# A change to a kernel

A Trainium2 kernel in raw Bass. Each change is traced through the code before it is run; then its result is given, and at the end why.

## The inputs

From the reference program:

~~~python
D_MODEL = 1024
BATCH = 1
SEQ = 512
DEPTH = 1
CHUNK = 64
N_META = 16
LN_EPS = 1e-5
RMS_EPS = 1e-6
HG_HEADS = 8
HG_DK = 128
HG_DV = D_MODEL // HG_HEADS
HG_K_WIDTH = HG_HEADS * HG_DK
HG_V_WIDTH = HG_HEADS * HG_DV
LRU_WIDTH = D_MODEL
LRU_BLOCKS = 8
LRU_BLOCK = LRU_WIDTH // LRU_BLOCKS
CONV_W = 4
LRU_C = 8.0
SPLIT_SIZES = (HG_K_WIDTH, HG_K_WIDTH, HG_V_WIDTH, HG_V_WIDTH, LRU_WIDTH, LRU_WIDTH, D_MODEL, D_MODEL)
IN_COLS = 2 * HG_K_WIDTH + 2 * HG_V_WIDTH + 2 * LRU_WIDTH + 2 * D_MODEL
N_EXPERTS = 64
TOP_K = 6
D_EXPERT = 256
D_SHARED = 256
ROUTED_SCALE = 2.5
EXPERT_BLOCK = 128
DEEPNORM_ALPHA = (2.0 * DEPTH) ** 0.25
DEEPNORM_BETA = (8.0 * DEPTH) ** -0.25
kernel_name = 'hybrid_hgrn2_rglru_moe_block'
~~~

The reference program's inputs, by name, type and shape:

~~~text
x: float32 [1, 512, 1024]
meta_tokens: float32 [16, 1024]
ln_in_g: float32 [1024]
ln_in_b: float32 [1024]
w_in: float32 [1, 1024, 8192]
b_in: float32 [1, 8192]
hg_lb_logits: float32 [2, 1024]
hg_norm_g: float32 [1, 128]
conv_w: float32 [1, 4, 1024]
conv_b: float32 [1, 1024]
lru_wa: float32 [1, 8, 128, 128]
lru_ba: float32 [1, 1024]
lru_wx: float32 [1, 8, 128, 128]
lru_bx: float32 [1, 1024]
lru_lambda: float32 [1, 1024]
w_out: float32 [1, 1024, 1024]
ln1_g: float32 [1, 1024]
ln1_b: float32 [1, 1024]
router_w: float32 [1, 1024, 64]
router_bias: float32 [1, 64]
we_gate: float32 [1, 64, 1024, 256]
we_up: float32 [1, 64, 1024, 256]
we_down: float32 [1, 64, 256, 1024]
ws_gate: float32 [1, 1024, 256]
ws_up: float32 [1, 1024, 256]
ws_down: float32 [1, 256, 1024]
ln2_g: float32 [1, 1024]
ln2_b: float32 [1, 1024]
~~~

## The kernel

This version passes the check below. Parts that the changes do not touch are left out, as marked.

~~~python
from contextlib import ExitStack
import numpy as np
import concourse.bass as bass
from concourse import mybir
P = 128
D = 1024
KB = D // P
META = 16
T = 512
TA = META + T
TT = T // P
HEADS = 8
# ... lines 13 to 18 left out
CHUNK = 64
SUB = 16
NSUB = CHUNK // SUB
NCH = T // CHUNK
CONV_W = 4
E = 64
TOP_K = 6
F = 256
SLOTS = 64
EXTRA = T * TOP_K // SLOTS
ITEMS = E + EXTRA
QUAD = 4
# ... lines 31 to 37 stand in the diff
ROUTED_SCALE = 2.5
GELU_A, GELU_B = 0.044715, 2.0 * 0.7978845608028654
# ... lines 40 to 47 left out
I32 = mybir.dt.int32
AX = mybir.AxisListType.X
class Steps:
    def __init__(self, eng, sem, base=0):
        self.eng, self.sem, self.base, self.n = eng, sem, base, 0
    def __call__(self, ins):
        self.n += 1
        ins.then_inc(self.sem, 1)
        self.eng.wait_ge(self.sem, self.base + self.n)
    def add(self, ins):
        self.n += 1
        ins.then_inc(self.sem, 1)
    def sync(self):
        self.eng.wait_ge(self.sem, self.base + self.n)
def program(nc, a, out, stop=9, dbg=None):
    with ExitStack() as whole:
        sems = {}
        def sem(name):
            if name not in sems:
                sems[name] = whole.enter_context(nc.semaphore(name))
            return sems[name]
        top = [(nc.sbuf_base + 63) // 64 * 64]
        def sb(name, shape, dt=F32, at=None):
            size = int(np.prod(shape[1:])) * (2 if dt == BF16 else 4)
            if at is None:
                at = top[0]
                top[0] += (size + 63) // 64 * 64
                assert top[0] <= nc.sbuf_usable_end, (name, top[0])
            return nc.alloc_sbuf_tensor_at(name, shape, dt, offset=at)
        pair = [whole.enter_context(nc.psum_tensor(f"pair{i}", [P, 1024], F32)) for i in range(4)]
        banks = [pair[i // 2][:, (i % 2) * 512:(i % 2) * 512 + 512] for i in range(8)]
        mem = {}
        mem["ident"] = sb("ident", [P, P])
# ... lines 81 to 104 stand in the diff
        experts(nc, a, sem, sb, banks, pair, mem, stop, dbg)
        if stop <= 4:
            dump(nc, sem, dbg, mem["acc"][:, :, :])
            return
        top[0] = phase
        output_norm(nc, a, sem, sb, mem, out)
# ... lines 111 to 132 stand in the diff
    g_row = sb("g_row", [P, D], at=low_end + 4 * T * 4)
    b_row = sb("b_row", [P, D], at=low_end + 6 * T * 4)
# ... lines 135 to 139 left out
    def split_hi(act, j, n):
        act.wait_ge(sem(f"w_here_{n // 2}"), 16 * j + 16)
        act.activation(w[:, n % PARTS, 0], w_raw[:, n // 2, n % 2], ACT.Copy).then_inc(sem("w_hi_ready"), 1)
    def split_lo(pool, j, n):
        pool.wait_ge(sem("w_hi_ready"), GROUPS * j + n + 1)
        pool.tensor_tensor(w[:, n % PARTS, 1], w_raw[:, n // 2, n % 2], w[:, n % PARTS, 0].bitcast(F32),
                           ALU.subtract).then_inc(sem("w_lo_ready"), 1)
# ... lines 147 to 149 left out
    both = top[0]
    with nc.Block() as block:
# ... lines 152 to 161 left out
        def _(sp):
            for t in range(TT):
                sp.dma_start(xin[:, t], a["x"][t * P:(t + 1) * P]).then_inc(x_here[t], 16)
            sp.dma_start(xin[0:META, TT], a["meta"]).then_inc(x_here[TT], 16)
            sp.dma_start(ident[:], a["ident"]).then_inc(consts, 16)
            sp.dma_start(cols[:, 0:2], a["norm_cols"]).then_inc(consts, 16)
# ... lines 168 to 176 left out
        def _(v):
# ... lines 178 to 203 left out
        def _(act):
# ... lines 205 to 209 left out
            for k in range(KB):
# ... lines 211 to 213 left out
                act.activation(h[k % 4][:], banks[k % 4][:, 0:T], ACT.Identity, scale=cols[:, 0, k:k + 1],
                               bias=cols[:, 1, k:k + 1]).then_inc(sem("h_ready"), 1)
# ... lines 216 to 218 left out
        def _(pe):
            pe.wait_ge(consts, 64)
            pe.wait_ge(xn_ready, TT + 1)
            for k in range(KB):
                if k >= 4:
                    pe.wait_ge(sem("h_ready"), k - 3)
                for t in range(TT):
                    last = pe.transpose(banks[k % 4][:, t * P:(t + 1) * P], acc[:, t, k::KB], ident[:])
                last.then_inc(tr_ready, 1)
            for k in range(KB):
                last = pe.transpose(banks[4][:, k * META:(k + 1) * META], xin[0:META, TT, k::KB],
                                    ident[0:META, 0:META])
            last.then_inc(tr_ready, 1)
        @block.gpsimd
        def _(pool):
            for n in range(PARTS):
                split_lo(pool, 0, n)
    if stop <= 1:
        dump(nc, sem, dbg, acc[:, :, :])
        return
    top[0] = both
    low[0] = raw_at
    with nc.Block() as block:
# ... lines 242 to 251 left out
        eb = sb_low("eb", [P, T])
        q_in = sb_low("q_in", [P, T])
        q_st = sb_low("q_st", [P, T])
# ... lines 255 to 279 stand in the diff
        B4, B7 = banks[6], banks[7]
        B5, B6 = banks[4], banks[5]
# ... lines 282 to 288 left out
        def _(sp):
# ... lines 290 to 304 left out
        def _(pe):
            for name in ("o_taken", "ri_taken", "l_taken", "hg_taken", "lru_taken"):
                pe.sem_inc(sem(name), 1)
            with pe.Fori(0, HEADS // 2) as r:
                for s in range(2):
                    j = 2 * r + s
                    def project(bank, g, meta_at=None, after=None):
# ... lines 312 to 317 left out
                        if meta_at is not None:
                            if after:
                                pe.wait_ge(sem(after), j + 1)
# ... lines 321 to 395 left out
        def _(act):
# ... lines 397 to 428 left out
                    act.wait_ge(pe_sem["x_done"], j + 1)
# ... lines 430 to 465 left out
        def _(v):
# ... lines 467 to 495 left out
            with v.Fori(0, HEADS // 2) as r:
                for s in range(2):
# ... lines 498 to 508 left out
                    mid = b4[:, :, :, SUB // 2 - 1:SUB // 2]
# ... lines 510 to 538 left out
                    for i in range(3):
                        ins = v.scalar_tensor_tensor(xc[:], xr[:, i:i + TA], c(C_W0 + i), xc[:], ALU.mult, ALU.add)
# ... lines 541 to 556 left out
                    for n in range(1, NCH):
                        ins = v.scalar_tensor_tensor(S[:, n], S[:, n - 1], eb[:, n * CHUNK - 1:n * CHUNK],
# ... lines 559 to 568 left out
                    v.tensor_tensor(pp[:], pp[:], u[:], ALU.mult).then_inc(sem("u2_ready"), 1)
# ... lines 570 to 591 left out
        def _(pool):
            gst = Steps(pool, sem("pool_step"))
            pool.wait_ge(sem("rows_here"), 32)
            for t in range(TT // 2, TT):
                residual(pool, gst, t)
            pool.sem_inc(sem("residual_done"), 1)
            with pool.Fori(0, HEADS) as j:
                for n in range(PARTS, GROUPS):
                    split_lo(pool, j, n)
                for n in range(PARTS):
                    split_lo(pool, j + 1, n)
    if stop <= 2:
        dump(nc, sem, dbg, merged[:, :, :])
# ... lines 605 to 613 stand in the diff
    rw = sb("rw", [P, KB, E])
# ... lines 615 to 621 stand in the diff
    before = sb("before", [P, P])
    before2 = sb("before2", [P, P])
    onehot = sb("onehot", [P, ITEMS])
# ... lines 625 to 630 stand in the diff
        def _(sp):
            sp.dma_start(g1[:], a["norm_rows"][2:3].broadcast_to([P, D])).then_inc(sem("ln1_here"), 16)
# ... lines 633 to 645 stand in the diff
                pe.wait_ge(sem("mix_taken"), t - 1)
                for n in range(2):
                    for j in range(HEADS):
                        last = project_out(pe, mem, banks, t, n, j)
                last.then_inc(sem("mix_done"), 1)
            for t in range(TT):
                pe.wait_ge(sem("h1_ready"), t + 1)
# ... lines 653 to 658 left out
        def _(v):
            st = Steps(v, sem("ln1_step"))
            def normed(t):
# ... lines 662 to 665 left out
                v.tensor_tensor(acc[:, t], acc[:, t], b1[:], ALU.add).then_inc(sem("h1_ready"), 1)
# ... lines 667 to 677 left out
            v.wait_ge(sem("ln1_here"), 32)
            for t in range(TT):
# ... lines 680 to 691 stand in the diff
                act.wait_ge(sem("var1_ready"), t + 1)
                act.activation(rs[:, t, 1:2], rs[:, t, 0:1], ACT.Sqrt).then_inc(sem("std1_ready"), 1)
# ... lines 694 to 707 stand in the diff
    above = sb("above", [P, TT, E])
    tie = sb("tie", [P, TT, E])
# ... lines 710 to 722 left out
    q2 = sb("q2", [1, 16])
    with nc.Block() as block:
# ... lines 725 to 735 stand in the diff
                                     start=(k == 0), stop=(k == KB - 1))
            last.then_inc(sem("logits_done"), 1)
# ... lines 738 to 782 left out
        def _(act):
            act.wait_ge(sem("logits_done"), 1)
            act.activation(sc[:].rearrange("p t e -> p (t e)"), R[:, 0:TT * E], ACT.Sigmoid).then_inc(sem("scores_ready"), 1)
            for j in range(2):
                act.wait_ge(sem("shared_up_done"), j + 1)
                act.activation(aT[:, j], banks[2 + j][:, :], ACT.Silu).then_inc(sem("silu_ready"), 1)
            act.wait_ge(sem("pwT_done"), 1)
            act.activation(pwT[:].rearrange("p t c -> p (t c)"), PO[:, :], ACT.Copy).then_inc(sem("pwT_ready"), 1)
        @block.vector
# ... lines 792 to 798 stand in the diff
                st.add(v.max(top8[:, t], bs[:, t]))
# ... lines 800 to 823 left out
            v.tensor_reduce(cnt[:, 1:2], tmp[:], AX, ALU.add).then_inc(sem("further_ready"), 1)
            for j in range(2):
                v.wait_ge(sem("silu_ready"), j + 1)
                v.wait_ge(sem("shared_up_done"), j + 3)
                v.tensor_tensor(aT[:, j], aT[:, j], banks[4 + j][:, :], ALU.mult).then_inc(sem("a_shared_ready"), 1)
# ... lines 829 to 832 left out
            st(v.tensor_scalar(d2[:], d1[:], cnt[:, 1:2], None, ALU.is_lt))
# ... lines 834 to 839 stand in the diff
                 .then_inc(sem("shared_taken"), 1)
            st.add(v.memset(mem["slot_of"][:, ITEMS:], -FAR))
# ... lines 842 to 848 stand in the diff
                if n < 2:
                    st(v.tensor_tensor(left[n + 1], left[n], w3[:, :, :, n], ALU.subtract))
            st.add(v.tensor_copy(mem["expert_of"][:], SM[0:1, 0:ITEMS]))
# ... lines 852 to 855 left out
            st(v.tensor_copy(mem["quads"][:], q2[:, 14:15]))
    if stop <= 3:
# ... lines 858 to 1149 stand in the diff
    b2 = sb("b2", [P, D])
# ... lines 1151 to 1153 left out
    with nc.Block() as block:
        @block.sync
        def _(sp):
            sp.dma_start(g2[:], a["norm_rows"][4:5].broadcast_to([P, D])).then_inc(sem("ln2_here"), 16)
            sp.dma_start(b2[:], a["norm_rows"][5:6].broadcast_to([P, D])).then_inc(sem("ln2_here"), 16)
            for t in range(TT):
                sp.wait_ge(sem("out_ready"), t + 1)
                sp.dma_start(out[t * P:(t + 1) * P], acc[:, t]).then_inc(sem("stored"), 16)
            sp.wait_ge(sem("stored"), 16 * TT)
        @block.scalar
        def _(act):
            for t in range(TT):
                act.wait_ge(sem("var2_ready"), t + 1)
                act.activation(rs[:, t, 1:2], rs[:, t, 0:1], ACT.Sqrt).then_inc(sem("std2_ready"), 1)
        @block.vector
        def _(v):
# ... lines 1170 to 1176 left out
            for t in range(TT):
# ... lines 1178 to 1184 left out
                v.tensor_tensor(acc[:, t], acc[:, t], b2[:], ALU.add).then_inc(sem("out_ready"), 1)
def dump(nc, sem, dbg, ap):
    with nc.Block() as block:
        @block.sync
        def _(sp):
            sp.dma_start(dbg, ap).then_inc(sem("dumped"), 16)
            sp.wait_ge(sem("dumped"), 16)
def layout(i):
# ... lines 1193 to 1224 left out
    w["before"] = (n[:, None] < n[None]).astype(np.float32)
    w["before2"] = w["before"] * (n[:, None] // E == n[None] // E).astype(np.float32)
# ... lines 1227 to 1233 stand in the diff
def kernel(**inputs):
# ... lines 1235 to 1244 left out
~~~

## The check

Each version is built for the chip and then run in the instruction-level simulator with its race detector on. The run must end, and the outputs must be finite and agree with the reference within bounds. A version can fail by a data race, a semaphore race, a deadlock, NaN or inf, wrong values, a read of memory that it has not written, or a refusal by the build. The simulator fills memory that was never written with NaN and refuses most reads of bytes that still belong to an earlier tile.

## Change 1, to the kernel above

~~~diff
--- before.py
+++ after.py
@@ -31,7 +31,10 @@
 QUADS_MAX = ITEMS // QUAD
 CHUNK_W = 2048
 CHUNKS = 3
-RAW = 6
+PAIR = 2
+RING = CHUNKS * QUAD
+TAB = 5
+MERGED_CHUNK = 4
 FAR = 4096.0
 ALPHA = 2.0 ** 0.25
 LN_EPS, RMS_EPS = 1e-5, 1e-6
@@ -81,24 +84,23 @@
         mem["ones"] = sb("ones", [P, P])
         mem["acc"] = sb("acc", [P, TT, D])
         raw_at = top[0]
-        mem["raw"] = sb("raw", [P, RAW, CHUNK_W])
-        mem["merged"] = sb("merged", [P, HEADS, T], at=raw_at + (RAW - 2) * CHUNK_W * 4)
-        persist = top[0]
-        mem["x_hi"] = sb("x_hi", [P, TT, KB, P], F32R)
-        mem["x_lo"] = sb("x_lo", [P, TT, KB, P], F32R)
+        mem["raw"] = sb("raw", [P, RING, CHUNK_W])
+        mem["merged"] = sb("merged", [P, HEADS, T], at=raw_at + MERGED_CHUNK * CHUNK_W * 4)
+        ring_end = top[0]
         mem["slot_of"] = sb("slot_of", [P, ITEMS + QUAD, TT])
-        mem["weight_of"] = sb("weight_of", [P, ITEMS, TT, 3], BF16)
+        mem["table"] = sb("table", [P, ITEMS + QUAD, TT, TAB], BF16)
         mem["expert_of"] = sb("expert_of", [1, ITEMS], I32)
         mem["quads"] = sb("quads", [1, 1], I32)
         mem["iota"] = sb("iota", [P, SLOTS])
         phase = top[0]
+        mem["h1_rows"] = nc.dram_tensor("h1_rows", (T, D), F32, kind="Internal").ap()
         mem["w_raw"] = sb("w_raw", [P, PAIRS, 2, D])
         after_w = top[0]
-        front(nc, a, sem, sb, banks, mem, stop, dbg, top, raw_at, persist, phase, after_w)
+        front(nc, a, sem, sb, banks, mem, stop, dbg, top, raw_at, ring_end, phase, after_w)
         if stop <= 2:
             return
         top[0] = after_w
-        out_and_route(nc, a, sem, sb, banks, pair, mem, stop, dbg)
+        out_and_route(nc, a, sem, sb, banks, pair, mem, stop, dbg, top, phase)
         if stop <= 3:
             return
         top[0] = phase
@@ -111,22 +113,28 @@
 def project_out(pe, mem, banks, t, n, j):
     return pe.matmul(banks[2 * (t % 2) + n][:, :], mem["merged"][:, j, t * P:(t + 1) * P],
                      mem["w_raw"][:, j // 2, j % 2, n * 512:(n + 1) * 512], start=(j == 0), stop=(j == HEADS - 1))
-def front(nc, a, sem, sb, banks, mem, stop, dbg, top, raw_at, persist, phase, after_w):
+def front(nc, a, sem, sb, banks, mem, stop, dbg, top, raw_at, ring_end, phase, after_w):
     ident, ones, acc, merged, w_raw = (mem[n] for n in ("ident", "ones", "acc", "merged", "w_raw"))
-    low, low_end = [raw_at], raw_at + (RAW - 2) * CHUNK_W * 4
+    low, low_end = [raw_at], raw_at + MERGED_CHUNK * CHUNK_W * 4
     def sb_low(name, shape):
         at = low[0]
         low[0] += int(np.prod(shape[1:])) * 4
         assert low[0] <= low_end
         return sb(name, shape, at=at)
-    top[0] = persist
+    top[0] = raw_at + (MERGED_CHUNK + 2) * CHUNK_W * 4
     hT = [sb(f"hT{n}", [P, KB, T], F32R) for n in range(2)]
     hTm = sb("hTm", [P, KB, META])
     par = [sb(f"par{s}", [P, NCOL]) for s in range(2)]
     lw = [sb(f"lw{s}", [P, 2, P]) for s in range(2)]
     cols = sb("cols", [P, 2, KB])
     cmask = sb("cmask", [P, CHUNK])
-    assert top[0] <= phase
+    mid, mid_end = [top[0]], phase
+    def sb_mid(name, shape):
+        at = mid[0]
+        mid[0] += (int(np.prod(shape[1:])) * 4 + 63) // 64 * 64
+        assert mid[0] <= mid_end, (name, mid, mid_end)
+        return sb(name, shape, at=at)
+    assert top[0] <= ring_end
     top[0] = after_w
     w = sb("w_parts", [P, PARTS, 2, D], F32R)
     reset = sb("reset", [P, TA])
@@ -255,25 +263,25 @@
         k_in = sb_low("k_in", [P, NSUB, NCH, CHUNK])
         k_st = sb("k_st", [P, TA])
         kT = sb("kT", [P, TT, P])
-        kTm = sb("kTm", [META, P])
+        kTm = sb_mid("kTm", [META, P])
         vt = sb("vt", [P, TT, P])
-        vm = sb("vm", [META, P])
-        sc = sb("sc", [P, TT, CHUNK])
+        vm = sb_mid("vm", [META, P])
+        sc = sb_low("sc", [P, TT, CHUNK])
         S = sb_low("S", [P, NCH, P])
         o2 = sb("o2", [P, T])
         vT = o2
-        vTm = sb("vTm", [P, META])
+        vTm = sb_mid("vTm", [P, META])
         rms = sb("rms", [P, T])
         y = sb("y", [P, T])
-        xr = sb("xr", [P, CONV_W - 1 + TA])
-        xc = sb("xc", [P, TA])
-        rr = sb("rr", [P, TA])
-        ii = sb("ii", [P, TA])
-        la = sb("la", [P, TA])
-        pp = sb("pp", [P, TA])
-        u = sb("u", [P, TA])
-        gx = sb("gx", [P, T])
-        gt = sb("gt", [P, T])
+        xr = sb_mid("xr", [P, CONV_W - 1 + TA])
+        xc = sb_mid("xc", [P, TA])
+        rr = sb_mid("rr", [P, TA])
+        ii = sb_mid("ii", [P, TA])
+        la = sb_mid("la", [P, TA])
+        pp = sb_mid("pp", [P, TA])
+        u = sb_mid("u", [P, TA])
+        gx = sb_mid("gx", [P, T])
+        gt = sb_mid("gt", [P, T])
         sg = [sb(f"sg{i}", [P, T]) for i in range(3)]
         eps = sb("eps", [P, 1])
         BF_, BQ_, BV_, BX_ = banks[0], banks[1], banks[2], banks[3]
@@ -605,9 +613,11 @@
 def load_chunk(sp, a, raw, sem, slot, expert, c):
     src = a["w_gate_up"][expert, :, c] if c < 2 else a["w_down"][expert]
     return sp.dma_start(raw[:, slot], src).then_inc(sem(f"raw_here_{slot}"), 16)
-def out_and_route(nc, a, sem, sb, banks, pair, mem, stop, dbg):
+def ring_slot(u, c):
+    return CHUNKS * u + c
+def out_and_route(nc, a, sem, sb, banks, pair, mem, stop, dbg, top, phase):
     ident, ones, acc, merged, raw = (mem[n] for n in ("ident", "ones", "acc", "merged", "raw"))
-    x_hi, x_lo = mem["x_hi"], mem["x_lo"]
+    h1_rows = mem["h1_rows"]
     g1 = sb("g1", [P, D])
     b1 = sb("b1", [P, D])
     h1T = sb("h1T", [P, KB, T])
@@ -615,7 +625,6 @@
     rbias = sb("rbias", [P, E])
     ws_gu = sb("ws_gu", [P, KB, 2 * F])
     ws_dn = sb("ws_dn", [P, 2, D])
-    aT = sb("aT", [P, 2, T])
     stats = sb("stats1", [P, TT, 2, 6])
     mv = sb("mv1", [P, TT, 2])
     rs = sb("rs1", [P, TT, 2])
@@ -625,6 +634,7 @@
     steps64 = sb("steps64", [P, 12])
     steps4 = sb("steps4", [P, 12])
     e_col = sb("e_col", [P, 1])
+    tok = sb("tok", [P, TT, 2])
     iota = mem["iota"]
     with nc.Block() as block:
         @block.sync
@@ -633,13 +643,18 @@
             sp.dma_start(b1[:], a["norm_rows"][3:4].broadcast_to([P, D])).then_inc(sem("ln1_here"), 16)
             for t, n in ((rw, "router_w"), (rbias, "router_bias"), (before, "before"), (before2, "before2"),
                          (steps64, "steps64"), (steps4, "steps4"), (e_col, "e_col"), (iota, "iota"),
-                         (onehot, "onehot")):
+                         (onehot, "onehot"), (tok, "tok")):
                 src = a[n].broadcast_to([P, E]) if n == "router_bias" else a[n]
                 sp.dma_start(t[:], src).then_inc(sem("route_here"), 16)
             sp.dma_start(ws_gu[:], a["ws_gate_up"]).then_inc(sem("shared_here"), 16)
             sp.dma_start(ws_dn[:], a["ws_down"]).then_inc(sem("shared_here"), 16)
-            for n in range(RAW - 2):
-                load_chunk(sp, a, raw, sem, n, n // CHUNKS, n % CHUNKS)
+            for t in range(TT):
+                for c in range(CHUNKS):
+                    if ring_slot(t, c) not in (MERGED_CHUNK, MERGED_CHUNK + 1):
+                        load_chunk(sp, a, raw, sem, ring_slot(t, c), t, c)
+            for t in range(TT):
+                sp.wait_ge(sem("h1_ready"), t + 1)
+                sp.dma_start(h1_rows[t * P:(t + 1) * P], acc[:, t]).then_inc(sem("h1_stored"), 16)
         @block.tensor
         def _(pe):
             for t in range(EARLY, TT):
@@ -680,12 +695,6 @@
                 normed(t)
                 if t + EARLY < TT:
                     mixed(t + EARLY)
-        @block.gpsimd
-        def _(pool):
-            for t in range(TT):
-                pool.wait_ge(sem("x_hi_ready"), t + 1)
-                pool.tensor_tensor(x_lo[:, t], acc[:, t].rearrange("p (q k) -> p k q", k=KB), x_hi[:, t].bitcast(F32),
-                                   ALU.subtract)
         @block.scalar
         def _(act):
             def root(t):
@@ -694,14 +703,13 @@
             for t in range(EARLY):
                 root(t)
             for t in range(TT):
-                act.wait_ge(sem("h1_ready"), t + 1)
-                act.activation(x_hi[:, t], acc[:, t].rearrange("p (q k) -> p k q", k=KB), ACT.Copy)\
-                   .then_inc(sem("x_hi_ready"), 1)
                 if t + EARLY < TT:
                     root(t + EARLY)
                 act.wait_ge(sem("h1T_done"), t + 1)
                 act.activation(h1T[:, :, t * P:(t + 1) * P], pair[2 + t % 2][:, :].rearrange("p (k c) -> p k c", k=KB),
                                ACT.Copy).then_inc(sem("h1T_taken"), 1)
+    top[0] = phase
+    aT = sb("aT", [P, 2, T])
     sc = sb("scores", [P, TT, E])
     bs = sb("biased", [P, TT, E])
     top8 = sb("top8", [P, TT, 8])
@@ -725,11 +733,11 @@
         R, PO, W_, SM = banks[0], banks[1], banks[6], banks[7]
         @block.sync
         def _(sp):
-            for n in range(RAW - 2, RAW):
+            for n in (MERGED_CHUNK, MERGED_CHUNK + 1):
                 load_chunk(sp, a, raw, sem, n, n // CHUNKS, n % CHUNKS)
         @block.tensor
         def _(pe):
-            pe.wait_ge(sem("route_here"), 16 * 9)
+            pe.wait_ge(sem("route_here"), 16 * 10)
             for t in range(TT):
                 for k in range(KB):
                     last = pe.matmul(R[:, t * E:(t + 1) * E], h1T[:, k, t * P:(t + 1) * P], rw[:, k],
@@ -792,7 +800,7 @@
         def _(v):
             st = Steps(v, sem("route_step"))
             each = lambda x, n=E: x.broadcast_to([P, TT, n])
-            v.wait_ge(sem("route_here"), 16 * 9)
+            v.wait_ge(sem("route_here"), 16 * 10)
             v.wait_ge(sem("scores_ready"), 1)
             st(v.tensor_tensor(bs[:], sc[:], each(rbias[:].rearrange("p (a e) -> p a e", a=1)), ALU.add))
             for t in range(TT):
@@ -834,6 +842,7 @@
             st(v.scalar_tensor_tensor(onehot[:, E:ITEMS], d1[:], 0.0, d2[:], ALU.is_ge, ALU.mult))
             st(v.tensor_scalar(d1[:], d1[:], -float(SLOTS), -float(SLOTS), ALU.mult, ALU.add))
             v.tensor_tensor(base[:, E:ITEMS], d1[:], onehot[:, E:ITEMS], ALU.mult).then_inc(sem("items_ready"), 1)
+            v.wait_ge(sem("h1_stored"), 16 * TT)
             for t in range(TT):
                 v.wait_ge(sem("shared_done"), t + 1)
                 v.scalar_tensor_tensor(acc[:, t], acc[:, t], ALPHA, pair[1 + t % 2][:, :], ALU.mult, ALU.add)\
@@ -842,7 +851,12 @@
             v.wait_ge(sem("tables_done"), 1)
             st.add(v.tensor_scalar(mem["slot_of"][:, 0:ITEMS].rearrange("p i t -> p t i"),
                                    R[:, 0:TT * ITEMS].rearrange("p (t i) -> p t i", t=TT), FAR, None, ALU.subtract))
-            w3 = mem["weight_of"][:].rearrange("p i t n -> p t i n")
+            table = mem["table"]
+            st.add(v.memset(table[:, ITEMS:], 0.0))
+            for m in range(2):
+                st.add(v.tensor_copy(table[:, 0:ITEMS, :, 3 + m],
+                                     tok[:, :, m].rearrange("p (i t) -> p i t", i=1).broadcast_to([P, ITEMS, TT])))
+            w3 = table[:, 0:ITEMS].rearrange("p i t n -> p t i n")
             left = [W_[:, 0:TT * ITEMS].rearrange("p (t i) -> p t i", t=TT), left1[:], left2[:]]
             for n in range(3):
                 st(v.tensor_copy(w3[:, :, :, n], left[n]))
@@ -858,292 +872,212 @@
         dump(nc, sem, dbg, acc[:, :, :])
 def experts(nc, a, sem, sb, banks, pair, mem, stop, dbg):
     ident, acc, raw, iota = (mem[n] for n in ("ident", "acc", "raw", "iota"))
-    x_parts, slot_of, weight_of = (mem["x_hi"], mem["x_lo"]), mem["slot_of"], mem["weight_of"]
-    split = [sb(f"split{n}", [P, 2, CHUNK_W], F32R) for n in range(CHUNKS)]
-    xg = sb("xg", [P, QUAD, KB, 2, SLOTS], F32R)
-    gu = sb("gu", [P, 2 * F])
-    act_s = sb("act_s", [P, 2, SLOTS])
-    act_a = sb("act_a", [P, 2, SLOTS])
-    a_in = sb("a_in", [P, 2, 2, SLOTS], F32R)
-    y_rest = sb("y_rest", [P, D])
-    Sr = sb("Sr", [P, TT, QUAD, SLOTS], F32R)
-    Sb = sb("Sb", [P, TT, QUAD, 2, SLOTS], BF16)
-    ST = [sb(f"ST{n}", [P, TT, P], F32R) for n in range(QUAD)]
-    wcol = sb("wcol", [P, QUAD])
-    y = [sb(f"y{n}", [P, D], F32R) for n in range(QUAD)]
-    two = sb("two", [P, SLOTS])
-    ident_b = sb("ident_b", [P, P], BF16)
-    GU, TR, WC, Y = banks[0], banks[1], banks[6], (pair[2], pair[3])
-    TURN = banks[2:4]
-    SUM = banks[4:8]
-    XG = (banks[6], banks[7], banks[2], banks[3])
-    LD = 1216
-    flat = lambda x: x.rearrange("p a s -> p (a s)")
+    slot_of, table, h1_rows = mem["slot_of"], mem["table"], mem["h1_rows"]
+    both = range(PAIR)
+    half = [slice(SLOTS * s, SLOTS * s + SLOTS) for s in both]
+    Sb = [sb(f"Sb{h}", [P, TT, PAIR, SLOTS], BF16) for h in both]
+    idx_f = [sb(f"idx_f{h}", [P, 1]) for h in both]
+    idx = [sb(f"idx{h}", [P, 1], I32) for h in both]
+    w_next = [sb(f"w_next{h}", [P, 1]) for h in both]
+    w_now = sb("w_now", [P, 1])
+    xg = [sb(f"xg{h}", [P, D]) for h in both]
+    xgT = [sb(f"xgT{h}", [P, KB, P]) for h in both]
+    act_s = sb("act_s", [P, F])
+    act_a = sb("act_a", [P, F])
+    aT = sb("aT", [P, 2, P])
+    y_hi = sb("y_hi", [P, D], F32R)
+    y_lo = sb("y_lo", [P, D], F32R)
+    ST = [sb(f"ST{h}", [P, T], F32R) for h in both]
+    tok_row = sb("tok_row", [P, T])
+    GU, XT, Y = banks[0], banks[2:4], banks[4:6]
+    SUM = (banks[6], banks[7], banks[1], banks[2], banks[3])
+    SHARED = 3
+    AT = GU[:, 0:2 * P]
+    ADDS = 2 * TT
+    flat = lambda x: x.rearrange("p u s -> p (u s)")
     def quads(eng):
         return eng.value_load(mem["quads"][0:1, 0:1], min_val=E // QUAD, max_val=QUADS_MAX)
     with nc.Block() as block:
         @block.sync
         def _(sp):
-            sp.dma_start(two[:], a["two"]).then_inc(sem("two_here"), 16)
-            def load(i, u, expert):
-                for c in range(CHUNKS):
-                    sp.wait_ge(sem(f"hi{c}_ready"), i - 1)
-                    sp.wait_ge(sem(f"lo{c}_dve"), i - 1)
-                    sp.wait_ge(sem(f"lo{c}_pool"), i - 1)
-                    sp.wait_ge(sem("two_here"), 16)
-                    load_chunk(sp, a, raw, sem, (CHUNKS * u + c) % RAW, expert, c)
-            for i in range(2, QUAD):
-                load(i, i, i)
-            n_quads = quads(sp)
-            with sp.Fori(1, n_quads) as q:
-                for u in range(QUAD):
-                    e = sp.value_load(mem["expert_of"][0:1, bass.ds(QUAD * q + u, 1)], min_val=0, max_val=E - 1)
-                    load(QUAD * q + u, u, e)
-            for c in range(2):
-                sp.wait_ge(sem(f"raw_here_{c}"), 32 * n_quads)
-                sp.sem_inc(sem(f"raw_here_{c}"), 16)
+            sp.dma_start(tok_row[:], a["tok_row"]).then_inc(sem("tok_row_here"), 16)
+            with sp.Fori(1, quads(sp)) as q:
+                for h in both:
+                    us = [PAIR * h + s for s in both]
+                    e = [sp.value_load(mem["expert_of"][0:1, bass.ds(QUAD * q + u, 1)], min_val=0, max_val=E - 1)
+                         for u in us]
+                    for c in range(2):
+                        sp.wait_ge(sem("gu_done"), 2 * (PAIR * q + h - PAIR) + c + 1)
+                        for u, expert in zip(us, e):
+                            load_chunk(sp, a, raw, sem, ring_slot(u, c), expert, c)
+                    sp.wait_ge(sem("y_done"), 2 * (PAIR * q + h - PAIR) + 2)
+                    for u, expert in zip(us, e):
+                        load_chunk(sp, a, raw, sem, ring_slot(u, 2), expert, 2)
         @block.tensor
         def _(pe):
-            def split_here(i, c):
-                for name in (f"hi{c}_ready", f"lo{c}_dve", f"lo{c}_pool"):
-                    pe.wait_ge(sem(name), i + 1)
-            def gather(r):
-                pe.wait_ge(sem("S_half"), r + 1)
+            def raw_here(q, h, c):
+                for s in both:
+                    pe.wait_ge(sem(f"raw_here_{ring_slot(PAIR * h + s, c)}"), 16 * q + 16)
+            def look_up(p, h, q):
+                pe.wait_ge(sem("S_built"), p + 1)
+                for t in range(TT):
+                    last = pe.matmul(GU[:, 0:PAIR * TAB], flat(Sb[h][:, t]),
+                                     table[:, bass.ds(QUAD * q + PAIR * h, PAIR), t], start=(t == 0), stop=(t == TT - 1))
+                last.then_inc(sem("look_done"), 1)
+            def turn_x(h, q):
+                pe.wait_ge(sem(f"xg_here_{h}"), 16 * q + 16)
                 for k in range(KB):
-                    if k >= 4:
-                        pe.wait_ge(sem("xg_act" if k % 2 == 0 else "xg_dve"), 4 * r + k // 2 - 1)
-                    for part in range(2):
-                        for t in range(TT):
-                            last = pe.matmul(XG[k % 4][:, part * 256:(part + 1) * 256], x_parts[part][:, t, k],
-                                             Sr[:, t].rearrange("p u s -> p (u s)"), start=(t == 0), stop=(t == TT - 1))
-                    last.then_inc(sem("x_done"), 1)
-            def gate_up(i, u):
+                    last = pe.transpose(XT[k // 4][:, (k % 4) * P:(k % 4 + 1) * P], xg[h][:, k::KB], ident[:])
+                    if k % 4 == 3:
+                        last.then_inc(sem("xt_done"), 1)
+            def gate_up(p, h, q):
+                pe.wait_ge(sem("look_free"), p + 2)
                 for c in range(2):
-                    split_here(i, c)
+                    pe.wait_ge(sem("xgT_ready"), 2 * p + c + 1)
+                    raw_here(q, h, c)
                     for k in range(KB // 2):
-                        for part in range(2):
-                            last = pe.matmul(GU[:, :], flat(xg[:, u, (KB // 2) * c + k]),
-                                             split[c][:, part, k * 2 * F:(k + 1) * 2 * F],
-                                             start=(c == 0 and k == 0 and part == 0),
-                                             stop=(c == 1 and k == KB // 2 - 1 and part == 1))
-                    last.then_inc(sem("gate_up_half"), 1)
-            def turn(i):
-                pe.wait_ge(sem("gu_ready"), i + 1)
-                for m in range(4):
-                    last = pe.matmul(TR[:, m * SLOTS:(m + 1) * SLOTS], gu[:, m * P:(m + 1) * P], two[:],
-                                     start=True, stop=True)
-                last.then_inc(sem("tr_done"), 1)
-            def down(i, u):
-                pe.wait_ge(sem("a_in_ready"), i + 1)
-                split_here(i, 2)
-                if u >= 2:
-                    pe.wait_ge(sem("y_ready"), i)
-                for n in range(2):
+                        for s in both:
+                            last = pe.matmul(GU[half[s], :], xgT[h][:, (KB // 2) * c + k, half[s]],
+                                             raw[:, ring_slot(PAIR * h + s, c), k * 2 * F:(k + 1) * 2 * F],
+                                             start=(c == 0 and k == 0), stop=(c == 1 and k == KB // 2 - 1))
+                    last.then_inc(sem("gu_done"), 1)
+            def scatter(n, h):
+                pe.wait_ge(sem("ST_ready"), n + 1)
+                pe.wait_ge(sem("y_ready"), 2 * n + 2)
+                for g in range(ADDS):
+                    t, m = g // 2, g % 2
+                    o, st = SUM[g % len(SUM)], ST[h][:, t * P:(t + 1) * P]
+                    if g == SHARED:
+                        pe.wait_ge(sem("xgT_ready"), 2 * n + 4)
+                    if g >= len(SUM):
+                        pe.wait_ge(sem("sum_free"), ADDS * n + g - len(SUM) + 1 + ADDS)
+                    pe.matmul(o, st, y_hi[:, m * 512:(m + 1) * 512], start=True, stop=False)
+                    pe.matmul(o, st, y_lo[:, m * 512:(m + 1) * 512], start=False, stop=True)\
+                      .then_inc(sem("sum_done"), 1)
+            def turn_a(p):
+                pe.wait_ge(sem("act_ready"), p + 1)
+                for j in range(2):
+                    last = pe.transpose(AT[:, j * P:(j + 1) * P], act_a[:, j * P:(j + 1) * P], ident[:])
+                last.then_inc(sem("at_done"), 1)
+            def down(p, h, q):
+                raw_here(q, h, 2)
+                for m in range(2):
                     for j in range(2):
-                        for part in range(2):
-                            last = pe.matmul(Y[u % 2][:, n * 512:(n + 1) * 512], flat(a_in[:, j]),
-                                             split[2][:, part, j * D + n * 512:j * D + (n + 1) * 512],
-                                             start=(j == 0 and part == 0), stop=(j == 1 and part == 1))
-                last.then_inc(sem("y_done"), 1)
-            def scatter(q, g0, g1):
-                for g in range(g0, g1):
-                    t, n = g // 2, g % 2
-                    pe.wait_ge(sem("sum_free"), 2 * TT * q + g + 1)
-                    for u in range(QUAD):
-                        last = pe.matmul(SUM[g % 4][:, :], ST[u][:, t], y[u][:, n * 512:(n + 1) * 512],
-                                         start=(u == 0), stop=(u == QUAD - 1))
-                    last.then_inc(sem("sum_done"), 1)
-            def slots_turned(q):
-                pe.wait_ge(sem("S_built"), q + 1)
-                pe.wait_ge(sem("sum_free"), 2 * TT * q + 2 * TT + 4)
-                for u in range(QUAD):
-                    for t in range(TT):
-                        at = (u % 2) * 512 + t * P
-                        pe.transpose(TURN[u // 2].bitcast(BF16)[:, at:at + P], flat(Sb[:, t, u]), ident_b[:])
-                        last = pe.matmul(WC[:, (u * TT + t) * 3:(u * TT + t) * 3 + 3], flat(Sb[:, t, u]),
-                                         weight_of[:, bass.ds(QUAD * q + u, 1), t], start=True, stop=True)
-                last.then_inc(sem("st_done"), 1)
-            pe.wait_ge(sem("two_here"), 16)
-            for name in ("y_done", "ST_act", "ST_dve"):
-                pe.sem_inc(sem(name), 1)
-            gather(0)
+                        for s in both:
+                            last = pe.matmul(Y[m][half[s], :], aT[:, j, half[s]],
+                                             raw[:, ring_slot(PAIR * h + s, 2), j * D + m * 512:j * D + (m + 1) * 512],
+                                             start=(j == 0), stop=(j == 1))
+                    last.then_inc(sem("y_done"), 1)
+            look_up(0, 0, 0)
+            pe.wait_ge(sem("look_free"), 1)
+            look_up(1, 1, 0)
+            turn_x(0, 0)
             n_quads = quads(pe)
             with pe.Fori(0, n_quads) as q:
-                i = QUAD * q
-                pe.wait_ge(sem("xg_act"), 4 * q + 4)
-                pe.wait_ge(sem("xg_dve"), 4 * q + 4)
-                gate_up(i, 0)
-                pe.wait_ge(sem("y_ready"), QUAD * q + 1)
-                pe.wait_ge(sem("ST_act"), q + 1)
-                pe.wait_ge(sem("ST_dve"), q + 1)
-                scatter(q, 0, 4)
-                turn(i)
-                scatter(q, 4, 8)
-                gate_up(i + 1, 1)
-                slots_turned(q)
-                down(i, 0)
-                turn(i + 1)
-                gate_up(i + 2, 2)
-                pe.wait_ge(sem("ST_dve"), q + 2)
-                down(i + 1, 1)
-                turn(i + 2)
-                gate_up(i + 3, 3)
-                down(i + 2, 2)
-                turn(i + 3)
-                pe.wait_ge(sem("ST_act"), q + 2)
-                pe.wait_ge(sem("y_ready"), i + 3)
-                gather(q + 1)
-                pe.wait_ge(sem("xg_act"), 4 * q + 7)
-                pe.wait_ge(sem("xg_dve"), 4 * q + 7)
-                down(i + 3, 3)
-            pe.wait_ge(sem("y_ready"), QUAD * n_quads + 1)
-            scatter(n_quads, 0, 8)
-        def here(eng, q, u, c):
-            n = CHUNKS * u + c
-            eng.wait_ge(sem(f"raw_here_{n % RAW}"), 16 * (2 * q + n // RAW) + 16)
-            return raw[:, n % RAW]
-        def xg_out(k):
-            return xg[:, :, k].rearrange("p u a s -> p a u s")
-        def xg_in(k):
-            return XG[k % 4].rearrange("p (a u s) -> p a u s", a=2, u=QUAD)
+                for h in both:
+                    p = PAIR * q + h
+                    gate_up(p, h, q)
+                    pe.wait_ge(sem("sum_free"), ADDS * p + ADDS)
+                    turn_x(1 - h, q + h)
+                    turn_a(p)
+                    scatter(p, 1 - h)
+                    pe.wait_ge(sem("aT_ready"), p + 1)
+                    look_up(p + 2, h, q + 1)
+                    down(p, h, q)
+            pe.wait_ge(sem("sum_free"), ADDS * PAIR * n_quads + ADDS)
+            scatter(PAIR * n_quads, 1)
         @block.scalar
         def _(act):
-            def split_hi(q, u, c):
-                act.activation(split[c][:, 0], here(act, q, u, c), ACT.Copy).then_inc(sem(f"hi{c}_ready"), 1)
-            def y_first(q, i, u):
-                act.wait_ge(sem("wcol_ready"), q + 1)
-                act.wait_ge(sem("y_done"), i + 2)
-                act.activation(y[u][0:SLOTS], Y[u % 2][0:SLOTS, :], ACT.Copy, scale=wcol[0:SLOTS, u:u + 1])\
-                   .then_inc(sem("y_hi_ready"), 1)
-            def take_x(r, k0, k1):
-                for k in range(k0, k1, 2):
-                    act.wait_ge(sem("x_done"), KB * r + k + 1)
-                    act.activation(xg_out(k), xg_in(k), ACT.Copy).then_inc(sem("xg_act"), 1)
-            for c in range(2):
-                split_hi(0, 0, c)
-            take_x(0, 0, KB)
+            def take_x(p, h):
+                for m in range(2):
+                    act.wait_ge(sem("xt_done"), 2 * p + m + 1)
+                    act.activation(xgT[h][:, 4 * m:4 * m + 4].rearrange("p k s -> p (k s)"), XT[m], ACT.Copy)\
+                       .then_inc(sem("xgT_ready"), 1)
+            take_x(0, 0)
             with act.Fori(0, quads(act)) as q:
-                for u in range(QUAD):
-                    i = QUAD * q + u
-                    act.wait_ge(sem("gate_up_half"), 2 * i + 1)
-                    split_hi(q, u + 1, 0)
-                    act.wait_ge(sem("gate_up_half"), 2 * i + 2)
-                    act.activation(gu[:], GU[:, :], ACT.Copy).then_inc(sem("gu_ready"), 1)
-                    split_hi(q, u + 1, 1)
-                    if u == 1:
-                        act.wait_ge(sem("st_done"), q + 1)
-                        for m in range(2):
-                            ins = act.activation(ST[m][:].rearrange("p t c -> p (t c)"),
-                                                 TURN[0].bitcast(BF16)[:, m * 512:(m + 1) * 512], ACT.Copy)
-                        ins.then_inc(sem("ST_act"), 1)
-                    act.wait_ge(sem("y_done"), i + 1)
-                    split_hi(q, u, 2)
-                    if 0 < u < QUAD - 1:
-                        y_first(q, i - 1, u - 1)
-                    act.wait_ge(sem("tr_done"), i + 1)
-                    act.activation(flat(act_s[:]), TR[:, 0:2 * SLOTS], ACT.Silu).then_inc(sem("silu2_ready"), 1)
-                take_x(q + 1, 0, 4)
-                y_first(q, QUAD * q + QUAD - 2, QUAD - 2)
-                take_x(q + 1, 4, KB)
-                y_first(q, QUAD * q + QUAD - 1, QUAD - 1)
-        def split_lo(eng, q, u, c, cols, name):
-            eng.wait_ge(sem(f"hi{c}_ready"), QUAD * q + u + 1)
-            n = CHUNKS * u + c
-            eng.tensor_tensor(split[c][:, 1, cols], raw[:, n % RAW, cols], split[c][:, 0, cols].bitcast(F32),
-                              ALU.subtract).then_inc(sem(name), 1)
+                for h in both:
+                    p = PAIR * q + h
+                    act.wait_ge(sem("gu_done"), 2 * p + 2)
+                    act.activation(act_s[:], GU[:, 0:F], ACT.Silu).then_inc(sem("silu2_ready"), 1)
+                    take_x(p + 1, 1 - h)
+                    act.wait_ge(sem("at_done"), p + 1)
+                    act.activation(aT[:].rearrange("p j s -> p (j s)"), AT, ACT.Copy).then_inc(sem("aT_ready"), 1)
+                    act.wait_ge(sem("w_ready"), p + 1)
+                    for m in range(2):
+                        act.wait_ge(sem("y_done"), 2 * p + m + 1)
+                        act.activation(y_hi[:, m * 512:(m + 1) * 512], Y[m], ACT.Copy, scale=w_now[:, 0:1])\
+                           .then_inc(sem("y_hi_ready"), 1)
         @block.vector
         def _(v):
-            def build(r):
-                at = slot_of[:, bass.ds(QUAD * r, QUAD)].rearrange("p u t -> p t u")\
+            def build(p, h, q):
+                at = slot_of[:, bass.ds(QUAD * q + PAIR * h, PAIR)].rearrange("p u t -> p t u")\
                     .rearrange("p t (u s) -> p t u s", s=1)
                 row = iota[:].rearrange("p (t u s) -> p t u s", t=1, u=1)
-                v.tensor_tensor(Sr[:], row.broadcast_to([P, TT, QUAD, SLOTS]), at.broadcast_to([P, TT, QUAD, SLOTS]),
-                                ALU.is_equal).then_inc(sem("S_half"), 1)
-            def lo(q, u, c):
-                split_lo(v, q, u, c, slice(0, LD), f"lo{c}_dve")
-            def take_x(r, k0, k1):
-                for k in range(k0, k1, 2):
-                    v.wait_ge(sem("x_done"), KB * r + k + 1)
-                    v.tensor_copy(xg_out(k), xg_in(k)).then_inc(sem("xg_dve"), 1)
-            def y_second(i, u):
-                v.wait_ge(sem("y_hi_ready"), i + 1)
-                v.scalar_tensor_tensor(y_rest[SLOTS:P], Y[u % 2][0:SLOTS, :], wcol[0:SLOTS, u:u + 1],
-                                       y[u][0:SLOTS].bitcast(F32), ALU.mult, ALU.subtract).then_inc(sem("y_rest"), 1)
-                v.wait_ge(sem("y_rest"), i + 1)
-                v.scalar_tensor_tensor(y[u][SLOTS:P], Y[u % 2][SLOTS:P, :], wcol[SLOTS:P, u:u + 1],
-                                       y_rest[SLOTS:P], ALU.mult, ALU.add).then_inc(sem("y_ready"), 1)
-            def add_up(q, g0, g1):
-                for g in range(g0, g1):
-                    v.wait_ge(sem("sum_done"), 2 * TT * q + g + 1)
+                v.tensor_tensor(Sb[h][:], row.broadcast_to([P, TT, PAIR, SLOTS]), at.broadcast_to([P, TT, PAIR, SLOTS]),
+                                ALU.is_equal).then_inc(sem("S_built"), 1)
+            def place(p, h):
+                v.wait_ge(sem("look_free"), p + 1)
+                v.tensor_scalar(ST[h][:], tok_row[:], idx_f[h][:, 0:1], None, ALU.is_equal).then_inc(sem("ST_ready"), 1)
+            def looked_up(p, h, after=None):
+                v.wait_ge(sem("look_done"), p + 1)
+                if after is not None:
+                    v.wait_ge(sem("ST_ready"), after + 2)
+                for s in both:
+                    v.tensor_reduce(idx_f[h][half[s], :], GU[half[s], s * TAB + 3:s * TAB + TAB], AX, ALU.add)\
+                     .then_inc(sem("idx_summed"), 1)
+                v.tensor_reduce(w_next[h][half[0], :], GU[half[0], 0:3], AX, ALU.add)
+                v.tensor_reduce(w_next[h][half[1], :], GU[half[1], TAB:TAB + 3], AX, ALU.add).then_inc(sem("look_free"), 1)
+                v.wait_ge(sem("idx_summed"), PAIR * p + PAIR)
+                v.tensor_copy(idx[h][:], idx_f[h][:]).then_inc(sem("idx_ready"), 1)
+            def add_up(n):
+                for g in range(ADDS):
+                    v.wait_ge(sem("sum_done"), ADDS * n + g + 1)
                     part = acc[:, g // 2, (g % 2) * 512:(g % 2 + 1) * 512]
-                    v.tensor_tensor(part, part, SUM[g % 4][:, :], ALU.add).then_inc(sem("sum_free"), 1)
-            build(0)
-            v.tensor_copy(ident_b[:], ident[:])
-            v.sem_inc(sem("sum_free"), 4)
-            for c in range(2):
-                lo(0, 0, c)
-            take_x(0, 1, KB)
+                    v.tensor_tensor(part, part, SUM[g % len(SUM)], ALU.add).then_inc(sem("sum_free"), 1)
+            build(0, 0, 0)
+            build(1, 1, 0)
+            looked_up(0, 0)
+            looked_up(1, 1)
+            v.sem_inc(sem("sum_free"), ADDS)
+            v.wait_ge(sem("tok_row_here"), 16)
             n_quads = quads(v)
             with v.Fori(0, n_quads) as q:
-                for u in range(QUAD):
-                    i = QUAD * q + u
-                    lo(q, u + 1, 0)
-                    if u == 0:
-                        add_up(q, 0, 4)
-                    lo(q, u + 1, 1)
-                    if u == 0:
-                        add_up(q, 4, 8)
-                    if u == 1:
-                        v.wait_ge(sem("st_done"), q + 1)
-                        v.tensor_reduce(wcol[:], WC[:, 0:QUAD * TT * 3].rearrange("p (u n) -> p u n", u=QUAD), AX,
-                                        ALU.add).then_inc(sem("wcol_ready"), 1)
-                        for m in range(2):
-                            ins = v.tensor_copy(ST[2 + m][:].rearrange("p t c -> p (t c)"),
-                                                TURN[1].bitcast(BF16)[:, m * 512:(m + 1) * 512])
-                        ins.then_inc(sem("ST_dve"), 1)
-                        build(q + 1)
-                    lo(q, u, 2)
-                    v.wait_ge(sem("silu2_ready"), i + 1)
-                    v.tensor_tensor(flat(act_a[:]), flat(act_s[:]), TR[:, 2 * SLOTS:4 * SLOTS], ALU.mult)\
-                     .then_inc(sem("aa_ready"), 1)
-                    v.wait_ge(sem("aa_ready"), i + 1)
-                    v.tensor_copy(a_in[:, :, 0], act_a[:]).then_inc(sem("a_hi_ready"), 1)
-                    v.wait_ge(sem("a_hi_ready"), i + 1)
-                    v.tensor_tensor(a_in[:, :, 1], act_a[:], a_in[:, :, 0].bitcast(F32), ALU.subtract)\
-                     .then_inc(sem("a_in_ready"), 1)
-                    if 0 < u < QUAD - 1:
-                        y_second(i - 1, u - 1)
-                take_x(q + 1, 1, 4)
-                y_second(QUAD * q + QUAD - 2, QUAD - 2)
-                take_x(q + 1, 5, KB)
-                y_second(QUAD * q + QUAD - 1, QUAD - 1)
-            add_up(n_quads, 0, 8)
+                for h in both:
+                    p = PAIR * q + h
+                    build(p + 2, h, q + 1)
+                    place(p, h)
+                    v.wait_ge(sem("silu2_ready"), p + 1)
+                    v.tensor_tensor(act_a[:], act_s[:], GU[:, F:2 * F], ALU.mult).then_inc(sem("act_ready"), 1)
+                    v.wait_ge(sem("y_ready"), 2 * p + 2)
+                    v.tensor_copy(w_now[:], w_next[h][:]).then_inc(sem("w_ready"), 1)
+                    add_up(p)
+                    v.wait_ge(sem("w_ready"), p + 1)
+                    looked_up(p + 2, h, p)
+                    for m in range(2):
+                        cols = slice(m * 512, (m + 1) * 512)
+                        v.wait_ge(sem("y_hi_ready"), 2 * p + m + 1)
+                        v.scalar_tensor_tensor(y_lo[:, cols], Y[m], w_now[:, 0:1], y_hi[:, cols].bitcast(F32),
+                                               ALU.mult, ALU.subtract).then_inc(sem("y_ready"), 1)
+            add_up(PAIR * n_quads)
         @block.gpsimd
         def _(pool):
-            def lo(q, u, c):
-                split_lo(pool, q, u, c, slice(LD, CHUNK_W), f"lo{c}_pool")
-            def copies(r):
-                for m in range(2):
-                    ins = pool.tensor_copy(Sb[:, :, :, m], Sr[:].bitcast(F32))
-                ins.then_inc(sem("S_built"), 1)
-            pool.wait_ge(sem("S_half"), 1)
-            copies(0)
-            for c in range(2):
-                lo(0, 0, c)
-            for n in range(QUAD):
-                pool.memset(y[n][:].bitcast(F32), 0.0)
-                ins = pool.memset(ST[n][:].bitcast(F32), 0.0)
-            ins.then_inc(sem("y_ready"), 1)
-            with pool.Fori(0, quads(pool)) as q:
-                for u in range(QUAD):
-                    lo(q, u + 1, 0)
-                    lo(q, u + 1, 1)
-                    if u == 2:
-                        pool.wait_ge(sem("S_half"), q + 2)
-                        pool.wait_ge(sem("st_done"), q + 1)
-                    lo(q, u, 2)
-                    if u == 2:
-                        copies(q + 1)
+            def gather(p, h):
+                pool.wait_ge(sem("idx_ready"), p + 1)
+                pool.sem_inc(sem("gather_begun"), 1)
+                pool.wait_ge(sem("h1_stored"), 16 * TT)
+                pool.indirect_dma_start(xg[h][:], None, h1_rows, bass.IndirectOffsetOnAxis(ap=idx[h][:, 0:1], axis=0))\
+                    .then_inc(sem(f"xg_here_{h}"), 16)
+            pool.memset(ST[1][:].bitcast(F32), 0.0).then_inc(sem("ST_ready"), 1)
+            for y in (y_hi, y_lo):
+                pool.memset(y[:].bitcast(F32), 0.0).then_inc(sem("y_ready"), 1)
+            gather(0, 0)
+            gather(1, 1)
+            n_quads = quads(pool)
+            with pool.Fori(0, n_quads) as q:
+                for h in both:
+                    gather(PAIR * q + h + 2, h)
+            for h in both:
+                pool.wait_ge(sem(f"xg_here_{h}"), 16 * n_quads + 16)
 def output_norm(nc, a, sem, sb, mem, out):
     acc = mem["acc"]
     g2 = sb("g2", [P, D])
@@ -1227,7 +1161,10 @@
     w["onehot"] = np.concatenate([np.tile(np.eye(E, dtype=np.float32), (2, 1)), np.zeros((P, EXTRA), np.float32)], axis=1)
     w["two"] = np.tile(np.eye(SLOTS, dtype=np.float32), (2, 1))
     w["iota"] = np.broadcast_to(np.arange(SLOTS, dtype=np.float32), (P, SLOTS))
+    w["tok"] = np.stack([np.broadcast_to(n[:, None], (P, TT)), np.broadcast_to(P * np.arange(TT)[None], (P, TT))],
+                        axis=2).astype(np.float32)
     w["e_col"] = (n % E).astype(np.float32).reshape(P, 1)
+    w["tok_row"] = np.broadcast_to(np.arange(T, dtype=np.float32), (P, T))
     w["steps64"] = np.broadcast_to(np.arange(1, 13, dtype=np.float32) * SLOTS, (P, 12))
     w["steps4"] = np.broadcast_to(np.arange(12, dtype=np.float32) * QUAD, (P, 12))
     return {k: np.ascontiguousarray(v) for k, v in w.items()}
~~~

### Trace

1. Hunks in order.
   - Constants: PAIR=2, RING=12, TAB=5 and MERGED_CHUNK=4 replace RAW=6.
   - Memory: `raw` becomes 12 slots of 8192 B, `x_hi`/`x_lo` go, `table` replaces `weight_of`, and DRAM `h1_rows` is new.
   - front: hT and others move to raw slot 6 onward, `sb_mid` is added, and `sc` becomes `sb_low`.
   - out_and_route: `tok`, loads of ten ring slots, the `h1_rows` store, the x split removed, `aT` moved to `phase`, `route_here` 160, an `h1_stored` wait, and table columns 3 and 4.
   - experts: rewritten with pair steps p=2q+h, an indirect gather, fp32 matmuls, and a one-hot `ST` from `tok_row`.
   - Inputs: `tok` and `tok_row`.

2. Space in out_and_route, since it is near the limit. ITEMS=112.
   - ident, ones and acc take 17408 B, and raw takes 98304.
   - slot_of 1856, table 4640, expert_of 448, quads 64 and iota 256 make 7264.
   - w_raw takes 32768 if PAIRS is 4. after_w is then base+155744.
   - g1 and b1 8192, h1T 16384, rw 2048, rbias 256, ws_gu 16384, ws_dn 8192, and small tiles 2048 bring the end to base+209248.
   - 208 KiB is 212992, so 3744 B remain for the base. The exact base is not printed, but nothing printed overflows.

3. Do the front overlays collide?
   - hT (32768 B), hTm, lw, cols and cmask start 49152 B into raw and end near 84900 plus the par tiles, below 98304.
   - `sb_mid` adds 512+512+64+2176+12672+4096=20032, about 105000 against a phase at 105568. NCOL is not printed, and `assert mid[0] <= mid_end` guards it.
   - Tables and iota there are written only in later blocks.
   - `merged` is slots 4 and 5, exactly 16384 B, and those slots are first loaded in the second routing block.

4. Does the `h1_rows` store race with the change of acc? SP waits `h1_ready` t+1. Vector waits `h1_stored` at 64, the full count of four DMAs, before scaling acc. The gathers wait for the same 64, and the Trainium skill's DMA page says the full increment means that the data landed.

5. Lookup values. Token parts 0..127 and 0,128,256,384 are exact in BF16. `table[:, ITEMS:]` is zero and slot_of there is -FAR, so a lookup at items 112..115 gives index 0. An empty slot has weight 0, so its scatter to token 0 adds zero.

6. Ring reloads. At q=1, h=0, SP waits `gu_done` 1 then 2, and `y_done` 2: those end the reads of p=0. `raw_here` at 16q+16 is one load per slot per quad. The counts match.

7. GU bank sharing.
   - `gate_up(p)` waits `look_free` p+2. The prelude gives 2 and each trip one more, so p=0 needs 2 and p=1 needs 3.
   - Silu precedes Vector's read through `silu2_ready`; `turn_a` follows `act_ready`; `look_up(p+2)` follows `aT_ready`. No overlap remains in the bank.
   - The two halves of gate_up write partitions 0-63 and 64-127. By the Trainium skill's PSUM page, zero regions are per bank × quadrant, so each `start` leaves the other half alone.

8. Gather buffers. Is `idx[h]` overwritten under a running gather? Vector's write for p+2 follows `look_done` p+3. PE issues that lookup after `turn_x` for p, which waited `xg_here_h`. The unused `gather_begun` is therefore harmless. At the tail each buffer has 1+N gathers, matching `16 * n_quads + 16`.

9. Y, y_hi and w_now. `scatter(p)` waits `y_ready` 2p+2 (two Pool memsets plus two per earlier step), so `down(p)` overwrites Y only after both readers. w_now is rewritten after the same count.

10. `ST_ready`: can different increments meet a wait? Pool's memset adds one and `place(0)` on Vector adds one; no printed line orders `place(0)` after Pool. PE's first wait for 1 comes after `turn_a(0)`, whose `act_ready` follows `place(0)` on Vector, so `place(0)` has already met it and it shows nothing of Pool's memset. The data is covered: PE also waits `y_ready` 2, which only Pool can supply then, after the ST memset in its queue. As a matter of semaphore discipline it remains a possible complaint.

11. SUM and XT share banks 2 and 3. `turn_x` waits `sum_free` 8p+8, which is the initial 8 plus all adds of earlier steps. In the other direction, `if g == SHARED:` makes scatter wait `pe.wait_ge(sem("xgT_ready"), 2 * n + 4)`. Count the increments.
    - `take_x(0, 0)` before the loop gives 2.
    - Trip p=0 runs `take_x(1, 1)`: 4. `scatter(0, 1)` needs 4, which is met.
    - Trip p=5 ends its take at 2+12=14; `scatter(5, 0)` needs 14, also met.
    - Last trip p=2N-1: the total is 2+4N; its scatter needs 2(2N-1)+4=4N+2, met.

12. What of the scatter after the loop? `scatter(PAIR * n_quads, 1)` has n=2N.
    - Its `ST_ready` wait is 2N+1: Pool's one plus 2N places, met.
    - `y_ready` 4N+2 is met.
    - `sum_free` before it, 16N+8, is the initial 8 plus 16N, met.
    - At g=3 it needs `xgT_ready` 4N+4. With N=16 that is 68, while Scalar has supplied 2+64=66.
    - Scalar's block ends with its Fori; no `take_x` follows it, and PE issues no further `turn_x`. No other line shown increments `xgT_ready`.
    - PE therefore stops at g=3, having issued sums 0..2. Vector's final `add_up(PAIR * n_quads)` waits for `sum_done` 16N+4 and stops too. The block cannot end.

13. Is the condition skipped on the last call? The test depends only on g; `n` enters the threshold and nothing bypasses it. The shortfall of exactly two, one `take_x`, holds for every N from 16 to 28.

14. Ranking. The missing pair of increments hangs the tail on every schedule. The shared `ST_ready` comes earlier but is only a possible race report, with its data ordered by `y_ready`. Space closes unless the base is large. The forecast is a hang in the final scatter, PE waiting on `xgT_ready` and Vector on `sum_done`.

Verdict before the run: it deadlocks (chance of passing: 3 in 100).

### Result

The version deadlocked.

~~~text
DeadlockException: Deadlock detected!
simulate(): machine quiescent with 14 timeline(s) still parked — deadlock:
  The program has branches, so an instruction said to be still to come may never run.
  Core 0: PE is stuck at I-2899 (Matmult, kernel.py:954): xgT_ready (Sem225) is 74 and must be >= 76. Everything found on this core that adds to it has run; ACT I-2982 (Activation, kernel.py:994) is the last in program order.
  Core 0: PL is stuck at I-3291 (EventSemaphore): barrier_Pool_Activation_PE_DVE_SP_gather (Sem96) is 2 and must be >= 4. SP I-3397 (Drain, just after kernel.py:1095) would add 1, but comes 9 instructions after I-3289, where SP is stuck; 5 more instructions would add to it.
  Core 0: DVE is stuck at I-3203 (TensorTensor, kernel.py:1036): sum_done (Sem232) is 291 and must be >= 292. PE I-2900 (Matmult, kernel.py:955) would add 1, but comes 1 instruction after I-2899, where PE is stuck; 4 more instructions would 
~~~

## Trying a fix

Step 12 found it. With `n_quads` 18, PE's tail scatter needs `xgT_ready` 4*18+4 = 76 and gets 2+4*18 = 74. DVE's `sum_done` 291 of 292 follows from that. The tail has no newer `turn_x`, so its wait must ask for 4N+2. The printed message is cut.

~~~diff
--- before.py
+++ after.py
@@ -942,5 +942,5 @@
                                              start=(c == 0 and k == 0), stop=(c == 1 and k == KB // 2 - 1))
                     last.then_inc(sem("gu_done"), 1)
-            def scatter(n, h):
+            def scatter(n, h, taken):
                 pe.wait_ge(sem("ST_ready"), n + 1)
                 pe.wait_ge(sem("y_ready"), 2 * n + 2)
@@ -949,5 +949,5 @@
                     o, st = SUM[g % len(SUM)], ST[h][:, t * P:(t + 1) * P]
                     if g == SHARED:
-                        pe.wait_ge(sem("xgT_ready"), 2 * n + 4)
+                        pe.wait_ge(sem("xgT_ready"), taken)
                     if g >= len(SUM):
                         pe.wait_ge(sem("sum_free"), ADDS * n + g - len(SUM) + 1 + ADDS)
@@ -981,10 +981,10 @@
                     turn_x(1 - h, q + h)
                     turn_a(p)
-                    scatter(p, 1 - h)
+                    scatter(p, 1 - h, 2 * p + 4)
                     pe.wait_ge(sem("aT_ready"), p + 1)
                     look_up(p + 2, h, q + 1)
                     down(p, h, q)
             pe.wait_ge(sem("sum_free"), ADDS * PAIR * n_quads + ADDS)
-            scatter(PAIR * n_quads, 1)
+            scatter(PAIR * n_quads, 1, 2 * PAIR * n_quads + 2)
         @block.scalar
         def _(act):
~~~

The loop keeps its threshold 2p+4. The tail asks for 4N+2, here 74, exactly what all calls of `take_x` supply, so banks 2 and 3 are still guarded. PE can then issue all eight sums and Vector can add them. No space or increment changes. The remaining risks are the mixed `ST_ready` increments of step 10, if the race check reports them only at the end, and wrong values that the hang hid. Chance of passing: 80 in 100.

The patched version passed the check.

The run confirms that the tail ends with the lower threshold and that no wrong values were hidden; it was not run on a chip. The patch cures the fault and gives up nothing. The tail's wait adds no order either, since the scatter of the last trip already waits for the same count. The `ST_ready` risk of the forecast did not show: those lines are unchanged and the check passed.

## Why change 1 failed

A threshold written for a loop trip counts what that trip's own `turn_x` sets in motion. A call after the loop has no such producer, and a wait above every increment that will ever come cannot end. The rule comes from the code's counts. The Trainium skill's hang page names unsatisfiable semaphore waits as a cause of hangs, so a chip would hang too (not run). Before the change `scatter` waited only for `sum_free`, and the waits for the next x stood in the loop body.

The trace in hindsight. The forecast was right, and steps 11 to 13 decided it. One size in step 2 is false: `sb` rounds up to 64 B, so `table` takes 4672 B, not 4640; the sums after it and the phase in step 3 (105600) are 32 B higher, leaving 3712 B for the base, which changes nothing in the verdict. The space sums of steps 2 and 3 rested partly on unprinted values (the base, PAIRS, NCOL); the build succeeding settles that doubt. The second doubt, the `ST_ready` count of step 10, stands unchanged in the patched version, so the check does not object to it there.

To carry over. When a loop body waits for the next trip's product, and the same helper is called once more after the loop, recount each of its waits for that call: a producer whose own calls end with the loop makes no further increment.
